# A change to a kernel

A Trainium2 kernel in raw Bass. Each change is traced through the code before it is run; then its result is given, and at the end why.

## The inputs

From the reference program:

~~~python
D_MODEL = 1024
BATCH = 1
SEQ = 512
DEPTH = 2
EPS = 1e-6
MLA_HEADS = 4
MLA_NOPE = 128
MLA_ROPE = 64
MLA_V = 128
MLA_Q_RANK = 384
MLA_KV_RANK = 256
MLA_ROPE_BASE = 10000.0
Q_BLOCK = 128
GLA_HEADS = 4
GLA_DK = 32
GLA_DV = 64
GLA_GATE_RANK = 16
GLA_GATE_NORM = 16.0
GLA_CHUNK = 64
RET_HEADS = 4
RET_DK = 32
RET_DV = 64
RET_CHUNK = 64
RET_ROPE_BASE = 10000.0
D_MIX = MLA_HEADS * MLA_V + GLA_HEADS * GLA_DV + RET_HEADS * RET_DV
IN_SIZES = (MLA_Q_RANK, MLA_KV_RANK, MLA_ROPE,
            GLA_HEADS * GLA_DK, GLA_HEADS * GLA_DK, GLA_HEADS * GLA_DV, GLA_GATE_RANK, GLA_HEADS * GLA_DV,
            RET_HEADS * RET_DK, RET_HEADS * RET_DK, RET_HEADS * RET_DV, RET_HEADS * RET_DV)
D_IN = sum(IN_SIZES)
D_FF = 2816
CONV_W = 3
DEPTH_2 = 1
HEAD_DIM = 64
BRANCH_WIDTH = D_MODEL // 2
A_GROUPS = ((128, 1), (512, 4), (2048, 16))
A_HEADS = BRANCH_WIDTH // HEAD_DIM
B_HEADS = BRANCH_WIDTH // HEAD_DIM
B_KV_HEADS = B_HEADS // 4
M_HEADS = 4
N_MEM = 256
def setup_inputs(seed=0):
    out = dict(first_inputs(seed))
    for name, value in second_inputs(seed + 1).items():
        if name != "x":
            out[name + "_2"] = value
    return out
def setup_inputs(seed=0):
    import zlib
    import numpy as np
    out = dict(_drawn_inputs(seed))
    spreads = {}
    factors = {'mla_q_norm': 3.836,
     'gla_b_gate': 8.0,
     'gla_out_norm': 7.28,
     'ret_out_norm': 7.267,
     'ffn_norm': 2.8,
     'ffn_conv_b': 3.773,
     'q_norm_2': 8.0,
     'k_norm_2': 8.0,
     'g_mem_2': 4.842}
    for name, (base, spread) in spreads.items():
        noise = np.random.default_rng([zlib.crc32(name.encode()), seed]).standard_normal(out[name].shape)
        drawn = base * np.exp(spread * noise) if base else spread * noise
        out[name] = __import__('jax').numpy.asarray(drawn.astype(out[name].dtype))
    for name, factor in factors.items():
        out[name] = (out[name] * factor).astype(out[name].dtype)
    return out
~~~

## The kernel

This version passes the check below. Parts that the changes do not touch are left out, as marked.

~~~python
import math
from collections import defaultdict
from contextlib import ExitStack
from functools import partial
import numpy as np
import concourse.bass as bass
from concourse import mybir
F32 = mybir.dt.float32
F32R = mybir.dt.float32r
BF16 = mybir.dt.bfloat16
U8 = mybir.dt.uint8
ALU = mybir.AluOpType
ACT = mybir.ActivationFunctionType
AX = mybir.AxisListType
P = 128
S = 512
NT = S // P
# ... lines 18 to 29 left out
RES = 4
# ... lines 31 to 50 left out
def constants():
# ... lines 52 to 91 left out
    rope = np.stack([mc, ms, rc, rs], 1).astype(f)
# ... lines 93 to 104 left out
def build(nc, A, out, PER):
    ctx = ExitStack()
    sems = {}
    def sem(name):
        if name not in sems:
            sems[name] = ctx.enter_context(nc.semaphore(name))
        return sems[name]
    with ctx:
        def sb(name, shape, dt=F32):
# ... lines 114 to 119 left out
        ident, swap64, swap32, dup, dup_swap, causal = (cm[:, i * P:(i + 1) * P] for i in range(6))
# ... lines 121 to 138 left out
        def at(name, kib, shape, dt=F32):
            n = int(np.prod(shape[1:])) * (4 if dt in (F32, F32R) else 2)
            assert (kib + H_KIB) * 1024 + n <= room, (name, kib, n, room)
            return nc.alloc_sbuf_tensor_at(name, shape, dt, offset=ARENA + int((kib + H_KIB) * 1024))
# ... lines 143 to 195 left out
        qk = at("qk", 48, [P, 2, 6, S])
        q_b = at("q_b", 48, [P, 5, S])
        k_b = at("k_b", 60, [P, 2, S])
        v_b = at("v_b", 58, [P, NT, P])
        q_m = at("q_m", 48, [P, 4, S])
        mem_in = at("mem_in", 40, [P, 2, D])
        km = at("km", 32, [P, M_HEADS, N_MEM])
        vm = at("vm", 36, [P, 2, S])
        mem_t = at("mem_t", 64, [P, KD, N_MEM])
        out_t = at("out_t", 48, [P, KD, S])
        o_br = at("o_br", 72, [P, NT, S])
# ... lines 207 to 214 stand in the diff
        ps = ctx.enter_context(nc.psum_tensor("ps", [P, 8, 512], F32))
        MAIN, STAT_BANK = 4, 7
        layer = {}
        count = defaultdict(int)
        total = {}
        def upto(eng, name, k=None):
            k = count[name] if k is None else k
            return layer[eng] * PER.get(name, 0) + CREDIT.get(name, 0) + k
        def tick(name, by=1):
            count[name] += by
            return by
# ... lines 226 to 229 left out
        def wsrc(name, l, c0, n, k0=0, k=None):
            a = A[name]
            k = a.shape[1] // P if k is None else k
# ... lines 233 to 282 left out
        C2_QK = 6
        C2_BQ = C2_QK + 12
        C2_GA = C2_BQ + 3
# ... lines 286 to 288 left out
        C2_KV = C2_MQ + 2
# ... lines 290 to 305 left out
        def mla_groups():
            groups = []
            for t in range(NT):
                insts = []
                for h in range(HEADS):
                    L, lo = (t + 1) * P, 64 * (h % 2)
# ... lines 312 to 322 left out
        def a_pairs():
            pairs = []
            for hp in range(A_HEADS // 2):
                buf = qk[:, hp % 2]
                for r in range(RES):
                    own = slice(r * P, r * P + P)
                    score = [(0, S, lambda lo, b=buf, o=own: (b[lo:lo + 64, 0, o], b[lo:lo + 64, 1, :]))]
                    for gi in (1, 2):
                        score.append((S + (gi - 1) * P, P,
                                      lambda lo, b=buf, o=own, g=gi: (b[lo:lo + 64, 2 * g, o], b[lo:lo + 64, 2 * g + 1, o])))
# ... lines 333 to 338 left out
        def b_pairs():
            pairs = []
# ... lines 341 to 358 left out
        T_BANK, O_BANK = 2, 1
# ... lines 360 to 370 left out
        def att_pe(pe, groups, probs, probs_t, fill={}, early={}, roped={}):
# ... lines 372 to 378 left out
                    pe.wait_ge(sem("roped"), upto(pe, "roped", roped[i]))
# ... lines 380 to 416 left out
        def att_act(act, groups, pr, pt, fill={}):
# ... lines 418 to 439 left out
        def att_dve(dve, groups, fill={}, early={}):
# ... lines 441 to 444 left out
            def norm(q):
# ... lines 446 to 455 left out
            for i, it in enumerate(insts):
                dve.wait_ge(sem("score"), upto(dve, "score", base + i + 1))
                if it.mask is not None:
                    c0, table = it.mask
                    n = table.shape[-1]
                    part = wide_ps(banks[i % len(banks)], c0 + n)[:, c0:c0 + n]
# ... lines 462 to 479 left out
        def pair_pe(pe, pairs, bank, ring, probs, probs_t, inv, fill={}, early=None, roped={}):
# ... lines 481 to 483 left out
                    pe.wait_ge(sem("roped"), upto(pe, "roped", roped[p]))
# ... lines 485 to 494 left out
            def turn(p, e):
# ... lines 496 to 499 left out
                if e == 0 and p and p % RES == 0:
                    pe.wait_ge(sem("norm_kept"), upto(pe, "norm_kept", hbase + p // RES))
# ... lines 502 to 509 left out
                    pe.wait_ge(sem("pair_out"), upto(pe, "pair_out", hbase + p // RES))
# ... lines 511 to 540 left out
        def pair_act(act, pairs, bank, pr, pt, norm, fill={}):
# ... lines 542 to 549 left out
            def copy(p, e):
                n = pairs[p].width
                act.wait_ge(sem("pt_done"), upto(act, "pt_done", base + 2 * p + e + 1))
                act.activation(pt[:, e, 0:n], wide_ps(T_BANK, n), ACT.Copy).then_inc(sem("pt_copied"), tick("pt_copied"))
                act.wait_ge(sem("pt_copied"), upto(act, "pt_copied"))
            def keep_norm(h):
                act.wait_ge(sem("norm_turned"), upto(act, "norm_turned", hbase + h + 1))
                if h:
                    act.wait_ge(sem("pair_out"), upto(act, "pair_out", hbase + h))
                act.activation(norm[:], ps[:, T_BANK, :], ACT.Copy).then_inc(sem("norm_kept"), tick("norm_kept"))
                act.wait_ge(sem("norm_kept"), upto(act, "norm_kept"))
            def slot(k):
                for f in fill.get(k, ()):
# ... lines 563 to 565 left out
            for p in range(PAIRS):
# ... lines 567 to 570 left out
                    exp(p + 1, 0)
                    exp(p + 1, 1)
                slot(3 * p + 1)
                if p % RES == RES - 1:
                    keep_norm(p // RES)
# ... lines 576 to 582 stand in the diff
                c = (2 * p + e) % 16
                part = wide_ps(bank(p, e), n)
                dve.wait_ge(sem("score"), upto(dve, "score", i + 1))
                if pairs[p].mask is not None:
                    dve.tensor_tensor(part, part, pairs[p].mask, ALU.add).then_inc(sem("masked"), tick("masked"))
                    dve.wait_ge(sem("masked"), upto(dve, "masked"))
                dve.tensor_reduce(stats[:, c:c + 1], part, AX.X, ALU.max, negate=True).then_inc(sem("nmax"), tick("nmax"))
                dve.wait_ge(sem("nmax"), upto(dve, "nmax"))
            def invert(h):
# ... lines 592 to 596 left out
                dve.tensor_copy(inv[:].rearrange("p (h d) -> p h d", h=8),
                                r.unsqueeze(2).to_broadcast([P, 8, HD])).then_inc(sem("pair_inv"), tick("pair_inv"))
                dve.wait_ge(sem("pair_inv"), upto(dve, "pair_inv"))
            def scale(h):
                dve.wait_ge(sem("pair_pv"), upto(dve, "pair_pv", RES * (hbase + h) + RES))
                dve.wait_ge(sem("norm_kept"), upto(dve, "norm_kept", hbase + h + 1))
                dve.tensor_tensor(o_br[:, h, :], ps[:, O_BANK, :], norm[:], ALU.mult).then_inc(sem("pair_out"), tick("pair_out"))
                dve.wait_ge(sem("pair_out"), upto(dve, "pair_out"))
            def slot(k):
                for f in fill.get(k, ()):
                    f()
            for p in range(PAIRS):
                h = p // RES
# ... lines 610 to 617 stand in the diff
                    scale(h - 1)
                slot(3 * p - 1)
                slot(3 * p)
            invert(RES - 1)
            slot(3 * PAIRS - 2)
# ... lines 623 to 626 left out
        def tiles_of(t):
            return [t[:, k] for k in range(t.shape[1])]
# ... lines 629 to 632 left out
        def norm_stat(pe, first, tiles, bank, weights=None):
            for i, t in enumerate(tiles):
                pe.wait_ge(sem("sq"), upto(pe, "sq", first + i + 1))
# ... lines 636 to 642 left out
        def norm_factor(act, first, bank, dim, dst):
            act.wait_ge(sem("stat"), upto(act, "stat", first + 1))
            n = dst.shape[-1]
            act.activation(dst, ps[:, bank, 0:n], ACT.Ln, bias=eps[:, 0:1], scale=1.0 / dim).then_inc(sem("log_ms"), tick("log_ms"))
# ... lines 647 to 649 left out
        def parts_act(act, first, hi, fulls, start=0):
            for k, t in enumerate(hi, start):
                act.wait_ge(sem("h_full"), upto(act, "h_full", first + k + 1))
                act.activation(t, fulls[k % 2], ACT.Copy).then_inc(sem("h_hi"), tick("h_hi"))
                act.wait_ge(sem("h_hi"), upto(act, "h_hi"))
        def parts_dve(dve, first, full, hi, lo, fulls):
            n = len(lo)
            def low(k):
                dve.wait_ge(sem("h_hi"), upto(dve, "h_hi", first + k + 1))
                dve.tensor_tensor(lo[k], fulls[k % 2], hi[k].bitcast(F32), ALU.subtract).then_inc(sem("h_lo"), tick("h_lo"))
# ... lines 660 to 672 left out
        def product(pe, dst, lhs, rhs, order, first=True, last=True, ready=None):
# ... lines 674 to 681 left out
        def features(pe, slot, half, K, hi, lo, bank, cols=P, n=S, k0=0, first=True, last=True, ready=None, order=None):
# ... lines 683 to 686 left out
        def two_tiles(pe, slot, K, hi, lo, banks, widths, ready, order=None, before={}, turn=None):
            wh, wl = slot_view(w_hi, slot, K), slot_view(w_lo, slot, K)
            order = order or range(K)
            for j, k in enumerate(order):
# ... lines 691 to 693 left out
                for half in range(2):
                    c, dst = slice(half * P, half * P + widths[half]), ps[0:widths[half], banks[half], :]
                    last = j == len(order) - 1
                    pe.matmul(dst, wh[:, k, c], hi[:, k, :], start=j == 0, stop=False)
                    pe.matmul(dst, wh[:, k, c], lo[:, k, :], start=False, stop=False)
                    ins = pe.matmul(dst, wl[:, k, c], hi[:, k, :], start=False, stop=last)
                    if last:
                        ins.then_inc(sem("tile_done"), tick("tile_done"))
        def tokens(pe, slot, half, K, hi, lo, bank, tiles=(0, 1), c0=0, n=256, ready=None):
            wh, wl = slot_view(w_hi, slot, K), slot_view(w_lo, slot, K)
            for j, t in enumerate(tiles):
                ins = product(pe, ps[:, bank, j * n:j * n + n],
                              lambda k: (hi[:, k, t * P:t * P + P], lo[:, k, t * P:t * P + P]),
# ... lines 707 to 713 stand in the diff
        def slots(*pairs_):
            out = defaultdict(list)
            for k, f in pairs_:
                out[k].append(f)
            return out
        FILL_M = {k: k for k in range(16)}
        sq_c = tiles_of(sq2) + [tmp[:, 2]]
        norm_tiles = {"x": (0, 8, 0), "q": (8, 3, 1), "kv": (11, 2, 2), "ffn": (13, 8, 3)}
        Y_ORDER = (4, 5, 6, 7, 0, 1, 2, 3)
        Y_BANKS = (7, 3, 4, 5, 6, 7, 3, 4)
        Z_KIND = "ffffttftt"
        PART = {"x": 0, "q": 8, "kv": 11, "y": 13, "ffn": 21}
        col = lambda c, n: g[:, c:c + n]
        fulls1 = [tmp[:, 0], tmp[:, 1]]
        x1 = [qk[:, j // 6, j % 6] for j in range(KD)]
        fulls3 = [qk[:, 1, 2], qk[:, 1, 3]]
# ... lines 730 to 737 left out
        def _(sp):
            sp.dma_start(cm[:, 0:P], A["c_main"][:, 0:P]).then_inc(sem("init_i"), 16)
            for t in range(NT):
                sp.dma_start(x_in[:, t], A["x"][0, t * P:t * P + P]).then_inc(sem("init_x"), 16)
            for name, c0, k in GAINS:
                sp.dma_start(gains_in[c0:c0 + k], A[name].rearrange("l (k p) -> k l p", p=P)).then_inc(sem("init_gain"), 16)
            sp.dma_start(gains_in[G_CONVW:G_CONVB],
                         A["ffn_conv_w"].rearrange("l w (k p) -> (w k) l p", p=P)).then_inc(sem("init_gain"), 16)
            sp.dma_start(cm[:, P:], A["c_main"][:, P:]).then_inc(sem("init_c"), 16)
            sp.dma_start(levels_in[:], A["c_levels"]).then_inc(sem("init_c"), 16)
            def load(c, slot, parts, K):
                sp.wait_ge(sem("w_split"), upto(sp, "w_split", c - 1))
                for c0, src in parts:
                    n = src.shape[-1]
                    sp.dma_start(slot_view(w_raw, slot, K)[:, :, c0:c0 + n], src).then_inc(sem(f"w_loaded{slot}"), 16)
            with sp.Fori(0, DEPTH) as l:
                layer[sp] = l
                for c, (K, parts) in enumerate(layer_chunks(l)):
                    load(c, c % 2, parts, K)
                    if c == C_OUT - 1:
                        sp.wait_ge(sem("tile_done"), upto(sp, "tile_done", 2 * C_UKV))
                        sp.dma_start(tab[:], A["c_rope"]).then_inc(sem("tab_loaded"), tick("tab_loaded", 16))
                with sp.Fori(0, KF // 2) as i:
                    for s in range(2):
                        f = 2 * i + s
                        sp.wait_ge(sem("w_split"), upto(sp, "w_split", C_UP + f - 1))
                        for half in range(2):
                            src = A["ffn_w_up"][bass.ds(l, 1), :, bass.ds(f * P + half * FF, P)]
                            sp.dma_start(slot_view(w_raw, s, KD)[:, :, half * P:half * P + P],
                                         src.rearrange("a (k p) n -> p (a k) n", p=P)).then_inc(sem(f"w_loaded{s}"), 16)
                with sp.Fori(0, 2) as i:
                    for j in range(6):
                        m, kg = 2 * i + j // 3, j % 3
                        sp.wait_ge(sem("w_split"), upto(sp, "w_split", C_DOWN + 6 * i + j - 1))
                        K = DOWN_K[kg]
                        for k0 in (0, K // 2):
                            src = A["ffn_w_down"][bass.ds(l, 1), (8 * kg + k0) * P:(8 * kg + k0 + K // 2) * P, bass.ds(m * 256, 256)]
                            sp.dma_start(slot_view(w_raw, j % 2, K)[:, k0:k0 + K // 2, :],
# ... lines 776 to 781 stand in the diff
                    sp.dma_start(win_in[:], A["c_win"]).then_inc(sem("win_loaded"), 16)
                    sp.dma_start(a_cos[:], A["c_arope"][:, 0]).then_inc(sem("win_loaded"), 16)
                    sp.dma_start(a_sin[:], A["c_arope"][:, 1]).then_inc(sem("win_loaded"), 16)
                if c == C2_MA:
                    sp.wait_ge(sem("pair_pv"), upto(sp, "pair_pv", PAIRS))
                    sp.dma_start(late[:], A["c_late"]).then_inc(sem("late_loaded"), 16)
                if c == C2_GB:
# ... lines 789 to 794 stand in the diff
            for r in range(2):
                sp.wait_ge(sem(f"out_stored{r}"), 16 * RES // 2)
            end_layer("sp")
        @block.gpsimd
# ... lines 799 to 846 left out
        def _(pe):
            def split_ready(c):
                pe.wait_ge(sem("w_split"), upto(pe, "w_split", c + 1))
            def bank_free(t):
                if not isinstance(t, int) or t > 3:
                    pe.wait_ge(sem("tile_copied"), upto(pe, "tile_copied", t - 3))
# ... lines 853 to 863 left out
            pe.wait_ge(sem("init_x"), 16 * NT)
# ... lines 865 to 872 left out
            for l in range(DEPTH):
                pe.transpose(ps[:, l, 0:G_N], gains_in[0:G_N, l, :], ident[0:G_N, 0:G_N]).then_inc(sem("gains_turned"), 1)
            pe.matmul(ps[0:1, 2, 0:1], ones[:, 0:1], ones[:, 0:1], start=True, stop=True).then_inc(sem("tile_done"), 1)
            with pe.Fori(0, DEPTH) as l:
# ... lines 877 to 879 left out
                def pairs(q, k, banks, heads=range(4)):
# ... lines 881 to 911 left out
                for t in range(2 * CH_Z):
                    kind = "t" if Z_KIND[t // 2] == "t" else "f"
# ... lines 914 to 921 left out
                        pe.wait_ge(sem("tile_copied"), upto(pe, "tile_copied", 2))
# ... lines 923 to 926 left out
                        pe.wait_ge(sem("tile_copied"), upto(pe, "tile_copied", 4))
# ... lines 928 to 952 left out
                        pe.wait_ge(sem("tile_copied"), upto(pe, "tile_copied", 2 * C_UKV))
                        pe.matmul(ps[:, 4, :], dup_swap[0:64, :], kg[0:64, :], start=True, stop=True)
                        pe.matmul(ps[:, 7, :], dup[0:64, :], kg[0:64, :], start=True, stop=True).then_inc(sem("rot"), tick("rot"))
                        for j in range(2):
                            pe.matmul(ps[:, 5 + j, :], swap64, qr[:, j, :], start=True, stop=True).then_inc(sem("rot"), tick("rot"))
                pe.wait_ge(sem("tile_copied"), upto(pe, "tile_copied", 2 * C_OUT))
                pe.wait_ge(sem("roped"), upto(pe, "roped", 3))
                def ret_halves():
                    for j in range(2):
                        pe.matmul(ps[:, 3 * j, :], swap32, lin[:, 2 + j, :], start=True, stop=True).then_inc(sem("rot"), tick("rot"))
                def ret_pairs(first):
                    if first == 0:
                        pe.wait_ge(sem("roped"), upto(pe, "roped", 5))
# ... lines 966 to 995 left out
                pe.wait_ge(sem("o_norm"), upto(pe, "o_norm", NT))
# ... lines 997 to 1011 left out
                with pe.Fori(0, 2) as i:
                    for q in range(2):
                        for part, K in enumerate(DOWN_K):
                            j = 3 * q + part
                            split_ready(C_DOWN + 6 * i + j)
                            pe.wait_ge(sem("hid_lo"), upto(pe, "hid_lo", 8 * part + K))
                            for half in range(2):
                                if part == 0:
                                    pe.wait_ge(sem("tile_copied"), upto(pe, "tile_copied", T_DOWN + 4 * i + 2 * q + half - 3))
                                features(pe, j % 2, half, K, hid_hi, hid_lo, 2 * q + half, k0=8 * part,
                                             first=part == 0, last=part == 2).then_inc(sem("tile_done"), tick("tile_done"))
# ... lines 1023 to 1028 left out
            def tile2(t, kind="f", K=KD, hi=h_hi, lo=h_lo, n=S, ready=None, part=None):
                c, half = t // 2, t % 2
                b = bank2[t]
                if part == 1:
                    features(pe, c % 2, half, K, hi, lo, b, first=False,
                             order=range(K // 2, K)).then_inc(sem("tile_done"), tick("tile_done"))
                    return
                if half == 0:
                    split_ready(c)
                if before2[t] is not None:
                    pe.wait_ge(sem("tile_copied"), upto(pe, "tile_copied", before2[t] + 1))
# ... lines 1040 to 1051 stand in the diff
                tile2(2 * c + 1, *a, **kw)
            def turn_branch(first):
                for k in range(4):
                    for r in range(RES):
                        ins = pe.transpose(ps[:, 4 + k, r * P:r * P + P], o_br[:, r, k * P:k * P + P], ident)
                    ins.then_inc(sem("o_turned"), tick("o_turned"))
            def merge_tile(c0, k, first, part=None):
                if k % 4 == 2:
                    pe.wait_ge(sem("h_lo"), upto(pe, "h_lo", first + 4))
                if k % 4 < 2:
# ... lines 1062 to 1096 stand in the diff
                          stop=True).then_inc(sem("stat"), tick("stat"))
            def turn_b(j):
                pe.wait_ge(sem("h_norm"), upto(pe, "h_norm", j + 1))
                if j > 1:
                    pe.wait_ge(sem("roped"), upto(pe, "roped", 24 + j - 1))
                pe.matmul(ps[:, 6 + j % 2, :], swap32, q_b[:, j, :], start=True, stop=True).then_inc(sem("rot"), tick("rot"))
            tile2(2 * C2_GA + 2)
# ... lines 1104 to 1106 left out
            tile2(2 * C2_GA + 3)
# ... lines 1108 to 1117 left out
            merge_tile(C2_MA, 2, 8)
            turn_b(4)
            merge_tile(C2_MA, 3, 8)
            pe.wait_ge(sem("roped"), upto(pe, "roped", 29))
            for j in range(2):
# ... lines 1123 to 1128 stand in the diff
            pe.wait_ge(sem("mem_loaded"), 16)
            for k in range(KD):
                if k > 3:
                    pe.wait_ge(sem("mem_t"), upto(pe, "mem_t", k - 3))
                for t in range(2):
                    ins = pe.transpose(ps[:, 4 + k % 4, t * P:t * P + P], mem_in[:, t, k * P:k * P + P], ident)
                ins.then_inc(sem("mem_turned"), tick("mem_turned"))
            tile2(2 * C2_GB + 2)
            pe.wait_ge(sem("mem_t"), upto(pe, "mem_t", 8))
            norm_stat(pe, 13, tiles_of(mem_sq), STAT_BANK)
            tile2(2 * C2_GB + 3)
            pe.wait_ge(sem("pair_out"), upto(pe, "pair_out", 2 * RES))
# ... lines 1141 to 1143 left out
            for j in range(4):
                chunk2(C2_KV + j, "f" if j < 2 else "m", hi=mem_hi, lo=mem_lo, n=N_MEM)
            pe.wait_ge(sem("tile_copied"), upto(pe, "tile_copied", 2 * C2_MB))
            pe.wait_ge(sem("h_lo"), upto(pe, "h_lo", 24))
            att_pe(pe, m_groups(), prob2, prob2_t,
                   fill={i: partial(merge_tile, C2_MB, k, 20) for i, k in FILL_M.items()})
# ... lines 1150 to 1156 left out
            for t in (2 * C2_OUT, 2 * C2_OUT + 1):
                pe.wait_ge(sem("tile_copied"), upto(pe, "tile_copied", before2[t] + 1))
# ... lines 1159 to 1172 left out
        def _(act):
            def copy_tile(tile, bank, dst, rows=P, func=ACT.Copy, n=S, **kw):
# ... lines 1175 to 1178 left out
                act.activation(dst, src, func, **kw).then_inc(sem("tile_copied"), tick("tile_copied"))
                act.wait_ge(sem("tile_copied"), upto(act, "tile_copied"))
            def high(c, slot, K, loaded):
                n = K * 256
                act.wait_ge(sem(f"w_loaded{slot}"), upto(act, f"w_loaded{slot}", 16 * loaded))
                act.activation(w_hi[:, slot, 0:n], w_raw[:, slot, 0:n], ACT.Copy).then_inc(sem("w_high"), 1)
            act.preload_act_table_set("natural_log_exp_and_others")
            for k in range(KD):
                act.wait_ge(sem("init_turn"), k + 1)
                act.activation(x_t[:, k], ps[:, MAIN + k % 4, :], ACT.Copy).then_inc(sem("init_xt"), 1)
            for l in range(DEPTH):
                act.wait_ge(sem("gains_turned"), l + 1)
                act.activation(gains[:, l], ps[:, l, 0:G_N], ACT.Copy).then_inc(sem("init_gains"), 1)
            for slot in range(2):
                act.wait_ge(sem(f"w_loaded{slot}"), 32)
                act.activation(w_hi[:, slot], w_raw[:, slot], ACT.Copy).then_inc(sem("w_high"), 1)
# ... lines 1195 to 1198 left out
            with act.Fori(0, DEPTH) as l:
# ... lines 1200 to 1316 left out
                for k in range(KD):
                    act.wait_ge(sem("x_mix"), upto(act, "x_mix", k + 1))
                    act.activation(h_hi[:, k], x_t[:, k], ACT.Copy, scale=col(G_FFN + k, 1)).then_inc(sem("h_hi"), tick("h_hi"))
                    act.wait_ge(sem("h_hi"), upto(act, "h_hi"))
                norm_factor(act, 3, STAT_BANK, D, rms_f[:])
                act.activation(spare[:, 4:5], eps[:], ACT.Copy).then_inc(sem("held_act"), tick("held_act"))
                act.preload_act_table_set("silu_and_others")
                with act.Fori(0, KF // 2) as i:
                    for s in range(2):
                        f = 2 * i + s
                        t = T_UP + 2 * f
                        act.wait_ge(sem("tile_copied"), upto(act, "tile_copied", t + 1))
# ... lines 1329 to 1337 left out
                        act.wait_ge(sem("tile_copied"), upto(act, "tile_copied", t + 2))
                        act.activation(hid_hi[:, bass.ds(f, 1), :].rearrange("p a n -> p (a n)"), b_sb[:], ACT.Copy).then_inc(sem("hid_hi"), 1)
                        act.wait_ge(sem("hid_hi"), upto(act, "hid_hi", f + 1))
                count["tile_copied"] = T_DOWN
                for n in ("conv0", "silu", "hid_hi"):
                    count[n] = KF
                with act.Fori(0, 2) as i:
                    act.wait_ge(sem("sq_sum"), upto(act, "sq_sum", KD + 4 * i))
                    for q in range(2):
# ... lines 1347 to 1350 left out
                        for half in range(2):
                            act.wait_ge(sem("tile_done"), upto(act, "tile_done", 2 * (C_DOWN + 6 * i + 3 * q + 2) + half + 1))
                            dst = (b_sb[:], rms_f[:])[half] if q == 0 else a_pad[:, half, 0:S]
                            act.activation(dst, ps[:, 2 * q + half, :], ACT.Copy).then_inc(sem("tile_copied"), 1)
                            act.wait_ge(sem("tile_copied"), upto(act, "tile_copied", T_DOWN + 4 * i + 2 * q + half + 1))
# ... lines 1356 to 1358 left out
                count["tile_copied"] = TILES_LAYER
# ... lines 1360 to 1371 left out
            def copy2(tile, dst, **kw):
                copy_tile(tile, bank2[tile], dst, **kw)
                c = tile // 2 + 2
                if tile % 2 and c < len(second):
                    slot, n = c % 2, second[c][0] * 128
                    loaded = sum(len(p_) for _, p_ in second[slot:c + 1:2])
                    act.wait_ge(sem(f"w_loaded{slot}"), upto(act, f"w_loaded{slot}", 16 * loaded))
                    for q in range(2):
                        act.activation(w_hi[:, slot, q * n:q * n + n], w_raw[:, slot, q * n:q * n + n],
                                       ACT.Copy).then_inc(sem("w_high"), 1)
            def merge_copy(b, c0, k):
                half, n = k % 2, 2 * (k // 4) + k % 2
                if k % 4 < 2:
                    if k > 3:
                        act.wait_ge(sem("merged"), upto(act, "merged", 8 * b + n - 1))
                    copy2(2 * c0 + k, gate_br[:, half], func=ACT.Tanh, scale=0.5, bias=g2[:, 32 + 8 * b + n:33 + 8 * b + n])
                else:
                    copy2(2 * c0 + k, y_br[:, half], scale=0.5)
            def branch_parts(first):
                parts_act(act, first, [gt_hi[:, k] for k in range(4)], fulls2)
# ... lines 1392 to 1398 stand in the diff
            for j in range(12):
# ... lines 1400 to 1411 stand in the diff
            parts_act(act, 8, [gt_hi[:, 2]], fulls2, 2)
            copy2(2 * C2_GA + 3, sgates[0][:, 3], func=ACT.Silu)
            act.preload_act_table_set("natural_log_exp_and_others")
            parts_act(act, 8, [gt_hi[:, 3]], fulls2, 3)
# ... lines 1416 to 1422 left out
            pair_act(act, b_pairs(), B_BANKS, prob_b, prob_bt, norm_bt,
                     fill=slots(*[(i, partial(merge_copy, 0, C2_MA, k)) for i, (k, part) in SLOT_B.items() if part != 0]))
            act.preload_act_table_set("silu_and_others")
            act.wait_ge(sem("pair_out"), upto(act, "pair_out", 2 * RES))
            for k in range(2):
                copy2(2 * C2_GB + k, sgates[1][:, k], func=ACT.Silu)
            for k in range(KD):
# ... lines 1430 to 1432 left out
                act.activation(mem_t[:, k], ps[:, 4 + k % 4, 0:N_MEM], ACT.Copy).then_inc(sem("mem_t"), tick("mem_t"))
# ... lines 1434 to 1436 left out
            for k in range(2, 4):
                copy2(2 * C2_GB + k, sgates[1][:, k], func=ACT.Silu)
# ... lines 1439 to 1441 left out
            for j in range(2):
                copy2(2 * C2_MQ + j, q_m[:, j], scale=P ** -0.5)
            branch_parts(20)
            for j in range(2, 4):
                copy2(2 * C2_MQ + j, q_m[:, j], scale=P ** -0.5)
# ... lines 1447 to 1453 stand in the diff
            for k in range(4):
                copy2(2 * C2_GM + k, sgates[2][:, k], func=ACT.Silu)
            act.preload_act_table_set("exp_and_others")
            branch_parts(24)
            def merged_high(k):
                act.wait_ge(sem("merged"), upto(act, "merged", 16 + k + 1))
                act.activation(h_hi[:, k], merged[:, k], ACT.Copy).then_inc(sem("h_hi"), tick("h_hi"))
# ... lines 1461 to 1476 left out
            for r in range(RES):
                for q in range(2):
                    act.wait_ge(sem("out_turned"), upto(act, "out_turned", 2 * r + q + 1))
                    act.activation(out_sb[:, r, q * 512:q * 512 + 512], ps[:, 4 + q, :], ACT.Copy).then_inc(sem("out_copied"), tick("out_copied"))
# ... lines 1481 to 1483 left out
        def _(dve):
# ... lines 1485 to 1511 left out
            def rope(no, z, rot, cos, sin, dst, t):
                dve.wait_ge(sem("rot"), upto(dve, "rot", no + 1))
                dve.tensor_tensor(dst, z, cos, ALU.mult).then_inc(sem("rope_cos"), tick("rope_cos"))
                dve.wait_ge(sem("rope_cos"), upto(dve, "rope_cos"))
                dve.tensor_tensor(t, rot, sin, ALU.mult).then_inc(sem("rope_sin"), tick("rope_sin"))
                dve.wait_ge(sem("rope_sin"), upto(dve, "rope_sin"))
                dve.tensor_tensor(dst, dst, t, ALU.add).then_inc(sem("roped"), tick("roped"))
                dve.wait_ge(sem("roped"), upto(dve, "roped"))
# ... lines 1520 to 1525 left out
            with dve.Fori(0, DEPTH) as l:
# ... lines 1527 to 1532 left out
                hi, lo = [h_hi[:, k] for k in range(KD)], [h_lo[:, k] for k in range(KD)]
# ... lines 1534 to 1670 left out
                    dve.wait_ge(sem("tile_copied"), upto(dve, "tile_copied", 2 * C_OUT + m + 1))
# ... lines 1672 to 1678 left out
                with dve.Fori(0, KF // 2) as i:
                    for s in range(2):
# ... lines 1681 to 1685 left out
                        dve.tensor_tensor(a_pad[:, s, 2:S + 2], ps[:, 2 * s, :], rms_f[:], ALU.mult).then_inc(sem("tile_copied"), 1)
# ... lines 1687 to 1698 left out
                        dve.tensor_tensor(b_sb[:], ps[:, 2 * s + 1, :], conv[:], ALU.mult).then_inc(sem("tile_copied"), 1)
                        dve.wait_ge(sem("tile_copied"), upto(dve, "tile_copied", t + 2))
# ... lines 1701 to 1709 left out
                with dve.Fori(0, 2) as i:
                    for q in range(2):
                        for part in range(2):
                            split_low(C_DOWN + 6 * i + 3 * q + part + 2, (3 * q + part) % 2, DOWN_K[(part + 2) % 3])
                        for half in range(2):
                            j = 2 * q + half
                            dve.wait_ge(sem("tile_copied"), upto(dve, "tile_copied", T_DOWN + 4 * i + j + 1))
# ... lines 1717 to 1740 left out
            def branch_parts(b, c0, first):
                def gated(k, dst):
                    dve.wait_ge(sem("tile_copied"), upto(dve, "tile_copied", 2 * c0 + k + 1))
# ... lines 1744 to 1750 left out
                parts_dve(dve, first, gated, [gt_hi[:, k] for k in range(4)], [gt_lo[:, k] for k in range(4)], fulls2)
            def merge(b, c0, k):
                half, n = k % 2, 2 * (k // 4) + k % 2
                dve.wait_ge(sem("tile_copied"), upto(dve, "tile_copied", 2 * c0 + k + 1))
                dst = merged[:, n]
                term = dst if b == 0 else tmp2[:]
                ins = dve.scalar_tensor_tensor(term, gate_br[:, half], 1.0, y_br[:, half], ALU.add, ALU.mult)
                if b:
                    ins.then_inc(sem("merge_term"), tick("merge_term"))
                    dve.wait_ge(sem("merge_term"), upto(dve, "merge_term"))
                    ins = dve.tensor_tensor(dst, dst, tmp2[:], ALU.add)
                ins.then_inc(sem("merged"), tick("merged"))
                dve.wait_ge(sem("merged"), upto(dve, "merged"))
            dve.wait_ge(sem("win_loaded"), 48)
# ... lines 1765 to 1778 stand in the diff
                dve.wait_ge(sem("roped"), upto(dve, "roped"))
# ... lines 1780 to 1789 stand in the diff
            def norm_b(j):
                dve.wait_ge(sem("rms"), upto(dve, "rms", 2 + j + 1))
                z = q_b[:, j]
                dve.scalar_tensor_tensor(z, z, g2[:, 56 + j // 4:57 + j // 4], rms_a[:], ALU.mult,
# ... lines 1794 to 1800 stand in the diff
            rope_b(1)
            norm_b(2)
            norm_b(3)
            norm_b(4)
# ... lines 1805 to 1813 left out
            pair_dve(dve, b_pairs(), B_BANKS, inv_b, norm_bt,
                     fill=slots(*[(i, partial(merge, 0, C2_MA, k)) for i, (k, part) in SLOT_B.items() if k % 4 > 1]))
# ... lines 1816 to 1879 left out
~~~

## The check

Each version is built for the chip and then run in the instruction-level simulator with its race detector on. The run must end, and the outputs must be finite and agree with the reference within bounds. A version can fail by a data race, a semaphore race, a deadlock, NaN or inf, wrong values, a read of memory that it has not written, or a refusal by the build. The simulator fills memory that was never written with NaN and refuses most reads of bytes that still belong to an earlier tile.

## Change 1, to the kernel above

~~~diff
--- before.py
+++ after.py
@@ -207,8 +207,10 @@
         prob2, prob2_t = at("prob2", 80, [P, 2, 768]), at("prob2_t", 86, [P, 2, 768])
         out_sb = at("out_sb", 72, [P, RES, D])
         tmp2 = at("tmp2", 92, [P, S])
+        v_feat = at("v_feat", 4, [P, S])
         prob_b, prob_bt = at("prob_b", 80, [P, 2, S]), at("prob_bt", 84, [P, 2, S])
-        inv_a, norm_a = at("inv_a", 12, [P, S]), at("norm_a", 14, [P, S])
+        inv_a, norm_a = at("inv_a", 0, [P, S]), at("norm_a", 2, [P, S])
+        swapped = at("swapped", 8, [P, 4, S])
         inv_b, norm_bt = at("inv_b", 88, [P, S]), at("norm_bt", 90, [P, S])
         fulls2 = [at("full0", 90, [P, S])[:], at("full1", 94, [P, S])[:]]
         a_sin, a_cos = at("a_sin", 46, [P, S]), at("a_cos", 94, [P, S])
@@ -576,7 +578,7 @@
                 slot(3 * p + 2)
             att_base["act"] += 2 * PAIRS
             att_base["act_pair"] += RES
-        def pair_dve(dve, pairs, bank, inv, norm, fill={}, between={}):
+        def pair_dve(dve, pairs, bank, inv, norm, fill={}):
             base, hbase = att_base["dve"], att_base["dve_pair"]
             def reduce(p, e):
                 i, n = base + 2 * p + e, pairs[p].width
@@ -610,8 +612,6 @@
                 if p and p % RES == 0:
                     invert(h - 1)
                 reduce(p, 0)
-                if p in between:
-                    between[p]()
                 reduce(p, 1)
                 slot(3 * p - 2)
                 if p and p % RES == 0:
@@ -707,7 +707,8 @@
                               lambda k: (wh[:, k, c0:c0 + n], wl[:, k, c0:c0 + n]), range(K),
                               ready=ready if j == 0 else None)
             return ins
-        SLOT_A = [(0, 1, 3, 4, 6, 7), range(9, 20, 2), range(21, 32, 2), range(33, 44, 2)]
+        SLOT_A = [(0, 0, 1, 2, 2, 3, 4, 4, 5, 6, 6, 7), range(8, 20), range(20, 32),
+                  (32, 33, 34, 35, 36, 37, 39, 40, 42, 43, 45, 46)]
         UNITS_B = [(k, part) for k in range(4, 16) for part in ((0, 1) if k % 4 < 2 else (None,))]
         SLOTS_B = sorted([3 * p + 1 for p in range(PAIRS - 1)] + [3 * p + 2 for p in (3, 7, 11)])
         SLOT_B = dict(zip(SLOTS_B, UNITS_B))
@@ -776,6 +777,16 @@
                                          src.rearrange("a (k p) n -> p (a k) n", p=P)).then_inc(sem(f"w_loaded{j % 2}"), 16)
             end_layer("sp")
             layer[sp] = 2
+            def swap_halves(hp, j, t):
+                n = 6 * hp + j
+                sp.wait_ge(sem("tile_copied"), upto(sp, "tile_copied", t + 1))
+                if n == 2:
+                    sp.wait_ge(sem("win_cast"), 1)
+                if n > 3:
+                    sp.wait_ge(sem("roped"), upto(sp, "roped", n - 3))
+                for b in range(4):
+                    sp.dma_start(swapped[32 * b:32 * b + 32, (n + 2) % 4], qk[32 * (b ^ 1):32 * (b ^ 1) + 32, hp % 2, j]).then_inc(
+                        sem(f"swapped{n % 4}"), 16)
             for c, (K, parts) in enumerate(second):
                 if c == C2_V:
                     sp.wait_ge(sem("stat"), upto(sp, "stat", 2))
@@ -789,6 +800,11 @@
                     sp.wait_ge(sem("h_lo"), upto(sp, "h_lo", 12))
                     sp.dma_start(mem_in[:], A["mem_2"][0].rearrange("(t p) d -> p t d", p=P)).then_inc(sem("mem_loaded"), 16)
                 load(c, c % 2, parts, K)
+                for hp in range(4):
+                    first = C2_QK + 3 * hp if hp else 0
+                    if first <= c - 2 < first + 3:
+                        for j in (2 * (c - 2 - first), 2 * (c - 2 - first) + 1):
+                            swap_halves(hp, j, 2 * first + j)
             for r in range(RES):
                 sp.wait_ge(sem("out_copied"), upto(sp, "out_copied", 2 * r + 2))
                 sp.dma_start(out[0].rearrange("(n r) d -> r n d", r=RES)[r], out_sb[:, r]).then_inc(sem(f"out_stored{r % 2}"), 16)
@@ -1040,12 +1056,12 @@
                 if part == 0:
                     features(pe, c % 2, half, K, hi, lo, b, last=False, order=range(K // 2))
                     return
-                if kind == "f" or (kind == "kv" and half == 0):
+                if kind == "f":
                     ins = features(pe, c % 2, half, K, hi, lo, b, n=n, ready=ready)
                 elif kind == "t":
                     ins = tokens(pe, c % 2, half, K, hi, lo, b, (2 * half, 2 * half + 1), ready=ready)
                 else:
-                    ins = tokens(pe, c % 2, half, K, hi, lo, b, range(hi.shape[-1] // P), half * P, P)
+                    ins = tokens(pe, c % 2, half, K, hi, lo, b, (half,))
                 ins.then_inc(sem("tile_done"), tick("tile_done"))
             def chunk2(c, *a, **kw):
                 tile2(2 * c, *a, **kw)
@@ -1062,35 +1078,27 @@
                     tile2(2 * c0 + k, part=part)
                 else:
                     tile2(2 * c0 + k, K=4, hi=gt_hi, lo=gt_lo)
-            def turn_qk(n, z, bank):
-                pe.matmul(ps[:, bank, :], swap64, z, start=True, stop=True).then_inc(sem("rot"), tick("rot"))
             split_ready(0)
             two_tiles(pe, 0, KD, h_hi, h_lo, bank2[0:2], (P, P), 0)
             chunk2(1)
             chunk2(2)
             for t in range(12):
                 tile2(2 * C2_V + t, "t")
-                if t in (1, 3):
-                    for j in range(4) if t == 1 else (4, 5):
-                        pe.wait_ge(sem("tile_copied"), upto(pe, "tile_copied", j + 1))
-                        if j > 3:
-                            pe.wait_ge(sem("roped"), upto(pe, "roped", j - 3))
-                        turn_qk(j, qk[:, 0, j, :], 4 + j % 4)
             def values_copied():
                 pe.wait_ge(sem("tile_copied"), upto(pe, "tile_copied", 2 * C2_V + 12))
-            def next_tile(hp, j):
-                if hp + j:
-                    pe.wait_ge(sem("rope_sin"), upto(pe, "rope_sin", 6 * (hp + 1) + (j if hp < 3 else 0)))
+            def next_tile(hp, j, part):
                 t = 2 * (C2_QK + 3 * hp + 3) + j
-                tile2(t, "kv" if t // 2 == C2_GA - 1 else "f")
-            def next_turn(hp, j):
-                pe.wait_ge(sem("tile_copied"), upto(pe, "tile_copied", 2 * (C2_QK + 3 * hp + 3) + j + 1))
-                turn_qk(6 * hp + 6 + j, qk[:, (hp + 1) % 2, j, :], 0)
+                tile2(t, part=part)
             pair_pe(pe, a_pairs(), A_BANKS, 1, prob2, prob2_t, inv_a,
-                    fill=slots(*[(SLOT_A[hp][j] + 1, partial(next_turn, hp, j)) for hp in range(3) for j in range(6)],
-                               *[(SLOT_A[hp][j], partial(next_tile, hp, j)) for hp in range(4) for j in range(6)]),
+                    fill=slots(*[(SLOT_A[hp][2 * j + part], partial(next_tile, hp, j, part))
+                                 for hp in range(4) for j in range(6) for part in range(2)]),
                     early=values_copied, roped={RES * hp: 6 * hp + 6 for hp in range(4)})
             chunk2(C2_GA)
+            pe.wait_ge(sem("tile_copied"), upto(pe, "tile_copied", 2 * C2_GA))
+            pe.wait_ge(sem("norm_kept"), upto(pe, "norm_kept", RES))
+            for t in range(NT):
+                ins = pe.transpose(ps[:, T_BANK, t * P:t * P + P], v_feat[:, t * P:t * P + P], ident)
+            ins.then_inc(sem("v_turned"), 1)
             def stat_b(j):
                 pe.wait_ge(sem("sq"), upto(pe, "sq", 8 + j + 1))
                 pe.matmul(ps[:, 4 + j % 2, :], late[:, 2 * P:3 * P], sq_b[:, j], start=True,
@@ -1123,6 +1131,7 @@
                 ins = pe.matmul(ps[:, 4 + j, :], late[:, j * P:j * P + P], q_b[:, 4, :], start=True, stop=True)
             ins.then_inc(sem("k_spread"), tick("k_spread"))
             pe.wait_ge(sem("k_b"), upto(pe, "k_b", 2))
+            pe.wait_ge(sem("v_kept"), 1)
             pair_pe(pe, b_pairs(), B_BANKS, 2, prob_b, prob_bt, inv_b,
                     fill=slots(*[(i, partial(merge_tile, C2_MA, k, 8, part)) for i, (k, part) in SLOT_B.items()]))
             chunk2(C2_GB)
@@ -1392,7 +1401,7 @@
             def copy_qk(hp, j):
                 copy2(2 * (C2_QK + 3 * hp if hp else 0) + j, qk[:, hp % 2, j], scale=HD ** -0.5 if j % 2 == 0 else 1.0)
             def copy_b(j):
-                copy2(2 * C2_BQ + j, q_b[:, j] if j < 5 else v_b[:])
+                copy2(2 * C2_BQ + j, q_b[:, j] if j < 5 else v_feat[:])
             act.wait_ge(sem("x1"), upto(act, "x1", KD))
             for j in range(6):
                 copy_qk(0, j)
@@ -1400,12 +1409,15 @@
                 copy2(2 * C2_V + j, av[:, 2 * (j % 2):2 * (j % 2) + 2, j // 2 * 256:j // 2 * 256 + 256])
             act.preload_act_table_set("exp_and_others")
             pair_act(act, a_pairs(), A_BANKS, prob2, prob2_t, norm_a,
-                     fill=slots(*[(SLOT_A[hp][j], partial(copy_qk, hp + 1, j) if hp < 3 else partial(copy_b, j))
+                     fill=slots(*[(SLOT_A[hp][2 * j + 1], partial(copy_qk, hp + 1, j) if hp < 3 else partial(copy_b, j))
                                   for hp in range(4) for j in range(6)]))
             act.preload_act_table_set("silu_and_others")
             act.wait_ge(sem("pair_out"), upto(act, "pair_out", RES))
             for k in range(2):
                 copy2(2 * C2_GA + k, sgates[0][:, k], func=ACT.Silu)
+            act.wait_ge(sem("v_turned"), 1)
+            act.activation(v_b[:], ps[:, T_BANK, :].rearrange("p (t n) -> p t n", t=NT), ACT.Copy).then_inc(sem("v_kept"), 1)
+            act.wait_ge(sem("v_kept"), 1)
             norm_sq(act, tiles_of(q_b), tiles_of(sq_b))
             parts_act(act, 8, [gt_hi[:, k] for k in (0, 1)], fulls2)
             copy2(2 * C2_GA + 2, sgates[0][:, 2], func=ACT.Silu)
@@ -1447,7 +1459,7 @@
             for j in range(4):
                 copy2(2 * C2_KV + j, km[:, j], n=N_MEM)
             for j in range(4):
-                copy2(2 * C2_KV + 4 + j, vm[:, :, j * P:j * P + P], n=256)
+                copy2(2 * C2_KV + 4 + j, vm[:, j % 2, j // 2 * 256:j // 2 * 256 + 256], n=256)
             act.preload_act_table_set("exp_and_others")
             att_act(act, m_groups(), prob2, prob2_t, fill={i: partial(merge_copy, 1, C2_MB, k) for i, k in FILL_M.items()})
             act.preload_act_table_set("silu_and_others")
@@ -1765,14 +1777,11 @@
             dve.tensor_copy(win[:], win_in[:]).then_inc(sem("win_cast"), 1)
             dve.wait_ge(sem("win_cast"), 1)
             def rope_qk(hp, j):
-                z = qk[:, hp % 2, j]
-                rope(6 * hp + j, z, ps[:, 4 + j % 4, :], a_cos[:], a_sin[:], z, tmp2[:])
-            def rope_early(hp, j):
-                dve.wait_ge(sem("rot"), upto(dve, "rot", 6 * hp + j + 1))
-                dve.tensor_tensor(tmp2[:], ps[:, 0, :], a_sin[:], ALU.mult).then_inc(sem("rope_sin"), tick("rope_sin"))
+                z, n = qk[:, hp % 2, j], 6 * hp + j
+                dve.wait_ge(sem("tile_copied"), upto(dve, "tile_copied", 2 * (C2_QK + 3 * hp if hp else 0) + j + 1))
+                dve.wait_ge(sem(f"swapped{n % 4}"), 64 * (n // 4 + 1))
+                dve.tensor_tensor(tmp2[:], swapped[:, (n + 2) % 4], a_sin[:], ALU.mult).then_inc(sem("rope_sin"), tick("rope_sin"))
                 dve.wait_ge(sem("rope_sin"), upto(dve, "rope_sin"))
-            def rope_late(hp, j):
-                z = qk[:, hp % 2, j]
                 dve.tensor_tensor(z, z, a_cos[:], ALU.mult).then_inc(sem("rope_cos"), tick("rope_cos"))
                 dve.wait_ge(sem("rope_cos"), upto(dve, "rope_cos"))
                 dve.tensor_tensor(z, z, tmp2[:], ALU.add).then_inc(sem("roped"), tick("roped"))
@@ -1780,10 +1789,7 @@
             for j in range(6):
                 rope_qk(0, j)
             pair_dve(dve, a_pairs(), A_BANKS, inv_a, norm_a,
-                     fill=slots(*[(SLOT_A[hp][j] + 1, partial(f, hp + 1, j)) for hp in range(3) for j in range(6)
-                                  for f in (rope_early, rope_late) if f is rope_late or (SLOT_A[hp][j] + 1) % 3 != 1]),
-                     between={(SLOT_A[hp][j] + 3) // 3: partial(rope_early, hp + 1, j) for hp in range(3) for j in range(6)
-                              if SLOT_A[hp][j] % 3 == 0})
+                     fill=slots(*[(SLOT_A[hp][2 * j + 1] + 2, partial(rope_qk, hp + 1, j)) for hp in range(3) for j in range(6)]))
             branch_parts(0, C2_GA, 8)
             dve.wait_ge(sem("late_loaded"), 16)
             ax_cos, ax_sin = late[:, 3 * P:3 * P + S], late[:, 3 * P + S:3 * P + 2 * S]
@@ -1794,7 +1800,7 @@
                                          ALU.mult).then_inc(sem("h_norm"), tick("h_norm"))
                 dve.wait_ge(sem("h_norm"), upto(dve, "h_norm"))
             def rope_b(j):
-                rope(24 + j, q_b[:, j], ps[:, 6 + j % 2, :], ax_cos, ax_sin, q_b[:, j], tmp2[:])
+                rope(j, q_b[:, j], ps[:, 6 + j % 2, :], ax_cos, ax_sin, q_b[:, j], tmp2[:])
             norm_b(0)
             norm_b(1)
             rope_b(0)
~~~

### Trace

1. Hunks in order.
   - Buffers: `v_feat` at 4 KiB and `swapped` (8 KiB) at 8 are new; `inv_a`/`norm_a` move from 12/14 to 0/2.
   - `pair_dve` loses `between`.
   - `SLOT_A` now holds 12 slots per head group, two parts per tile.
   - SP gains `swap_halves`, with semaphores `swapped0..3`.
   - `tile2` drops the "kv" kind, and its token branch takes `(half,)`.
   - PE loses `turn_qk`, so there are no `rot` ticks for Q/K, and gains the V transposes into bank 2 (`v_turned`).
   - PE waits on `v_kept` before the B pairs.
   - ACT copies V to `v_feat`, then bank 2 to `v_b`; the `vm` indexing changes.
   - DVE has a new `rope_qk`, and `rope_b` counts `rot` from j instead of 24+j.

2. Space. `swapped` is 4*512*4 = 8192 bytes, spanning 8 to 16 KiB. `inv_a` is 0 to 2, `norm_a` 2 to 4 and `v_feat` 4 to 6. These do not meet each other, and `qk` (48 to 72), `a_sin` (46), `tmp2` (92) and `a_cos` (94) lie elsewhere. The printed lines do not give the places of `sq2`, `win_in`, `av`, `late` and `sgates`, so an overlap with them can be neither shown nor excluded.

3. Is the swap the permutation that the matmul gave? `swapped[32*b...]` takes `qk[32*(b ^ 1)...]`: 0↔1 and 2↔3, which exchanges the 32-row halves of each 64-row head. Both sides are [32, 512] F32, the partition is dim 0 only, and DMA reaches SBUF on both sides. The contents of `swap64` are hidden; `constants` would have to put the sign in the sine table. The name and the product `rot * sin` suit a plain permutation.

4. Semaphore counts. Tile n issues four DMAs of +16 on `swapped{n%4}`. DVE waits `64 * (n // 4 + 1)`: n=0 needs 64, n=4 needs 128 on the same semaphore, n=23 needs 384 on `swapped3`. Can increments of n+4 help meet the wait of n? For n>3 SP first waits `roped` ≥ n-3, so rope n-4 is finished, and that rope had already waited for its full 64. No mixture is possible, and a full count means that all data has landed, as the Trainium skill's DMA page requires.

5. Slot reuse in `swapped`: n=0 uses 2, n=1 uses 3, n=2 uses 0, n=3 uses 1, n=4 uses 2. The wait of n=4 on `roped` 1 covers the read by rope 0. For n=2, `win_cast` is awaited, which protects a `win_in` at slots 0 and 1. SP handles n=2 at c=3 (chunk 1), and the `win_in` load is issued at the start of that same c=3, so this wait can be satisfied. n=0 and n=1 write 12 to 16 KiB after `tile_copied` 1 and 2. PE executes matmuls in program order, so any earlier PE read of old bytes there precedes that tile.

6. In-place write of `qk`: DVE writes `z` only after `swapped` is complete, so the DMA source read has finished. DVE also waits on `tile_copied` itself. The sine product goes to `tmp2` and is awaited before the cosine product and the add.

7. Does SP's new order close a cycle? Act's `copy2` of an odd tile in chunk c-2 waits for the load of chunk c; SP issues `load(c)` before the swaps of c-2. For hp=1, n=6 comes at c=11, after its load. The copy of j=3 (slot 4) needs load 12, which follows swaps n=6 and 7, needing the slot-2 copy and `roped` 4. Middle: hp=2, j=1 (slot 11) needs load 14, after n=10 and 11, which need `roped` 8; rope 7 stands at DVE slot 4. Last: hp=3 follows the same pattern one group later. All dependencies point backwards.

8. Rope deadlines. hp=1 copies sit at slots 0, 2, 3, 4, 6, 7, so ropes sit at 2, 4, 5, 6, 8, 9. DVE slot 9 comes at p=3, before `reduce(4, 0)`, and PE's pair 4 waits for `roped` 12. hp=2 ends at slot 21 (p=7), before pair 8; hp=3 ends at 33 (p=11), before pair 12. No reduction of the dependent pair precedes its ropes.

9. Buffer overwrite by the early copies: hp index 1 copies first at slot 9 into half 0, which pairs 0 to 3 score. Act runs `exp(p + 1, ...)` before `slot(3*p + 1)`, so pair 3 has been scored before slot 9. The next groups copy at 21 and 33, after pairs 7 and 11. `q_b` (48 to 58) lies within half 0 (48 to 60) and does not touch half 1 of hp=3.

10. Split tiles. Part 0 uses `last=False`, part 1 `first=False`, on the same bank without a second clear. The removed `rope_sin` wait guarded bank 0 against the rotation result, which no longer exists; tile reuse keeps the `before2` wait. At slots 2 and 6, part 1 of one tile precedes part 0 of the next, and the latter can wait for Act's copy in the same-numbered slot. Part 1 has already been issued there, so the copy's input exists. Whether PE's slot 6 stands after the turns that Act needs lies in left-out lines. Act's slot 2 follows its copies of that pair and the exps of the next, so it likely asks for no later PE work.

11. V path. The V tile is feature-major in `v_feat`. PE waits `tile_copied` ≥ 2*C2_GA, which includes tile 2*C2_GA-1, and `norm_kept` RES. Could another Act read of bank 2 still be pending? The numbering puts `keep_norm` at line 575, directly before `slot(3*p + 2)`, so no `copy` follows it at p=15. The four transposes fill bank 2 with [token, feature] blocks; Act reads them as (t n) into `v_b`. ACT may read PSUM. `v_turned` and `v_kept` are raised once and compared raw with 1. PE waits for `v_kept` before the next score/turn phase reuses bank 2 and reads `v_b`. Tile banks of GA and MA in between are hidden.

12. Does Act stall before that? It copies both GA tiles first, and PE issues `chunk2(C2_GA)` before its V waits. `pair_out` RES comes from DVE's A pairs. No circle appears.

13. Memory values: `(half,)` yields tokens half*128.. and 256 columns; tile 4+j lands in `vm[:, j % 2, j // 2 * 256...]`. Chunk and half agree, with 256 elements on each side.

14. `rot`: without 24 Q/K ticks, `turn_b(j)` is tick j+1, and `rope(j, ...)` waits for j+1. `roped` still has 24 before it, so `24 + j - 1` stays right.

15. Forecast. No printed line produces a fault. The riskiest access is the DMA reuse of `swapped`, closed by `upto(sp, "roped", n - 3)` together with the 64-step wait. What remains uncertain is the hidden tenants of 0 to 16 KiB and the hidden bank table. A pass is the expected result.

Verdict before the run: it passes the check (chance of passing: 75 in 100).

### Result

The version passed the check. It also gave the right result on a Trainium2 chip.

## Why change 1 passed

A near version failed with a data race:

~~~text
PsumBankConflict: PSUM bank conflict (core 0): PE WRITE(ps) and the earlier Activation READ(ps) both use PSUM bank 2, partitions 0-31, and nothing orders them: the earlier instruction is Activation instruction #842 and engine PE is only synchronized with Activation instructions through #839.
Prior Instruction I-9561 : ACT Activation wait:S[pair_out]>=3 out=[dt.float32@norm_a_125_set:[[512, 128], [1, 512]]] in=[dt.float32@ps_set+1024:[[4096, 128], [1, 512]], 0, 1, 0] func=ActivationFunctionType.Copy  update:S[norm_kept]++1
[cut]
~~~

From that version to this one (the hunks that bear on the fault; 5 others are left out):

~~~diff
--- before.py
+++ after.py
@@ -1081,4 +1096,5 @@
             chunk2(C2_GA)
             pe.wait_ge(sem("tile_copied"), upto(pe, "tile_copied", 2 * C2_GA))
+            pe.wait_ge(sem("norm_kept"), upto(pe, "norm_kept", RES))
             for t in range(NT):
                 ins = pe.transpose(ps[:, T_BANK, t * P:t * P + P], v_feat[:, t * P:t * P + P], ident)
~~~

The riskiest change is that PE now transposes `v_feat` into `ps[:, T_BANK, ...]`, bank 2, which ACT reads in the A pairs. ACT's last such read is `keep_norm(3)`. At p = 15 it follows `slot(3 * p + 1)`, slot 46, where the last copy, `copy_b(5)`, raises `tile_copied`. So `tile_copied` at `2 * C2_GA` does not cover that read. Inside `pair_pe` the printed `norm_kept` wait reaches only `p // RES` = 3. The added `pe.wait_ge(sem("norm_kept"), upto(pe, "norm_kept", RES))` asks for the fourth.

The near version lacked that line. Its message names the pair: a PE write and ACT instruction #842, `wait:S[pair_out]>=3`, output `norm_a_125_set`, with PE synchronized only through #839. In `keep_norm` a `pair_out` wait of 3 is h = 3, the last call. The deciding rule is in the message and the skill's PSUM page: two engines on one bank and quadrant must be ordered.

Another new hazard is reuse of four `swapped` slots. `upto(sp, "roped", n - 3)` makes DMA n follow the rope that read n - 4, and DVE's wait for 64 more per reuse needs all four DMAs. No run of a version without that wait is shown.

The trace in hindsight. The forecast was right. Step 11 decided it: it listed `norm_kept` RES beside `tile_copied` and placed `keep_norm` after the last `copy`, though it did not say that `tile_copied` alone misses it. Recounted: n = 23 needs 64 * 6 = 384; ropes of the first group fall at slots 2, 4, 5, 6, 8, 9; copy of tile 25 awaits load 14. Step 2 left the hidden tenants of 0 to 16 KiB open, step 10 the place of PE's slot 6, and step 11 the bank table; the pass and the right chip result settle these for the tested run. Step 3 guessed at `swap64`'s contents, step 5 at the place of `win_in`, and steps 9 to 11 inferred order around left-out lines.

To carry over. When a change gives a PSUM bank to a new writer after a loop, find the last read of that bank by another engine and check that the writer's wait or a barrier covers that read, for example by counting the read itself or a later compute instruction of the same engine, directly or through another engine that had waited for it, and not only an earlier one.
